# A change to a kernel

A Trainium2 kernel in raw Bass. Each change is traced through the code before it is run; then its result is given, and at the end why.

## The inputs

From the reference program:

~~~python
D_MODEL = 1024
BATCH = 1
SEQ = 256
DEPTH = 1
D_MIX = D_MODEL
HEAD_DIM = 64
G_WIDTH = D_MIX // 4
R_WIDTH = 3 * D_MIX // 8
M_WIDTH = D_MIX - G_WIDTH - R_WIDTH
G_HEADS = G_WIDTH // HEAD_DIM
R_HEADS = R_WIDTH // HEAD_DIM
M_HEADS = M_WIDTH // HEAD_DIM
CHUNK = 128
W_LORA = 64
A_LORA = 64
G_LORA = 128
CONV_K = 3
G_PROJ = 2 * G_WIDTH
R_PROJ = 3 * R_WIDTH + W_LORA + A_LORA + G_LORA
M_PROJ = 4 * M_WIDTH + 4 * M_HEADS
P_IN = G_PROJ + R_PROJ + M_PROJ
N_EXPERTS = 32
TOP_K = 4
D_FF = D_MODEL
SWIGLU_LIMIT = 7.0
SWIGLU_ALPHA = 1.702
MOE_BLOCK = 256
LN_EPS = 1e-5
RWKV_GN_EPS = 64e-5
DEEPNORM_ALPHA = (2 * DEPTH) ** 0.25
DEEPNORM_BETA = (8 * DEPTH) ** -0.25
kernel_name = 'hybrid_gmlp_rwkv7_mlstm_moe_encoder'
~~~

The reference program's inputs, by name, type and shape:

~~~text
x: float32 [1, 256, 1024]
w_in: float32 [1, 1024, 3480]
gmlp_ln_g: float32 [1, 256]
gmlp_ln_b: float32 [1, 256]
gmlp_ws: float32 [1, 4, 128, 128]
gmlp_bs: float32 [1, 4, 128]
rwkv_mu: float32 [1, 2, 1408]
rwkv_w0: float32 [1, 2, 384]
rwkv_w2: float32 [1, 2, 64, 384]
rwkv_a0: float32 [1, 2, 384]
rwkv_a2: float32 [1, 2, 64, 384]
rwkv_g2: float32 [1, 128, 384]
rwkv_k_k: float32 [1, 384]
rwkv_k_a: float32 [1, 384]
rwkv_r_k: float32 [1, 6, 64]
rwkv_ln_g: float32 [1, 384]
rwkv_ln_b: float32 [1, 384]
mlstm_conv_w: float32 [1, 3, 768]
mlstm_conv_b: float32 [1, 768]
mlstm_gate_b: float32 [1, 24]
mlstm_ln_g: float32 [1, 384]
w_out: float32 [1, 1024, 1024]
ln1_g: float32 [1, 1024]
ln1_b: float32 [1, 1024]
router_w: float32 [1, 1024, 32]
router_b: float32 [1, 32]
exp_w1: float32 [1, 32, 1024, 2048]
exp_b1: float32 [1, 32, 2048]
exp_w2: float32 [1, 32, 1024, 1024]
exp_b2: float32 [1, 32, 1024]
ln2_g: float32 [1, 1024]
ln2_b: float32 [1, 1024]
~~~

## The kernel

This version passes the check below. Parts that the changes do not touch are left out, as marked.

~~~python
import numpy as np
import concourse.bass as bass
from concourse import mybir
from contextlib import ExitStack
P = 128
D = 1024
S = 256
KD = D // P
NCH = S // P
HD = 64
RH = 6
RW = RH * HD
NP = RH // 2
GW = 256
NE = 32
TOPK = 4
SLOTS = 64
AHEAD = 8
MAXPASS = S // SLOTS
F = 1024
R0 = 512
M0 = R0 + 3 * RW + 256
PIN = M0 + 4 * RW + 24
LEVELS = (2, 4, 8, 16, 32, 64)
KAPPA = float(np.exp(-0.5))
ALPHA = 2.0 ** 0.25
LN_EPS = 1e-5
GN_EPS = 64e-5
BIG = 1e30
C_ID, C_BONE = 0, 128
C_MASK2 = 256
C_GM = C_MASK2 + 512
C_X2 = C_GM + 2 * len(LEVELS) * P
C_HSEL = C_X2 + 2 * P
C_SELM = C_HSEL + 2
C_ONES = C_SELM + RH * P
C_IOTA = C_ONES + P
NCONST = C_IOTA + P
# ... lines 39 to 45 left out
        before = (row < col) if d == 0 else (row > col)
# ... lines 47 to 62 left out
ROWS = {}
# ... lines 64 to 68 left out
NROWS = _n
T_TILES = ([("C", 0, "v", 2), ("C", 128, "wa", 0), ("C", 256, "gd", 0)]
# ... lines 71 to 73 left out
MU_COL = {"r": 0, "k": 3, "v": 6, "wa": 9, "gd": 10}
NR = 11
NT = len(T_TILES)
PIECES = {"C": (R0 + 1024, 384, 2), "A": (R0, 512, 3), "B": (R0 + 512, 512, 4), "D": (M0, 512, 5),
          "E": (M0 + 512, 256, 0), "F": (M0 + 768, 384, 1), "G": (M0 + 1152, 408, 0), "H": (0, 512, 1)}
FILLS = ((0, 2, 0), (0, 3, 1), (1, 2, 0), (1, 3, 1), (0, 0, 2), (0, 1, 0), (1, 0, 2), (1, 1, 0))
OUT_ORDER = ((0, 1), (5, 6), (7, 2), (3, 4))
TOK_TILES = [(p, c) for p in "FGH" for c in range(NCH)]
def encoder_kernel(nc, t, out, dbg=None):
    f32 = mybir.dt.float32
    i32 = mybir.dt.int32
    ALU = mybir.AluOpType
    ACT = mybir.ActivationFunctionType
    X = mybir.AxisListType.X
    ctx = ExitStack()
    with ctx:
        def sem(name):
            return ctx.enter_context(nc.semaphore(name))
        SLOT = 4096
        ring = ctx.enter_context(nc.sbuf_tensor("ring", [P, 6 * SLOT], f32))
        POOLN = 28620
        pool_t = ctx.enter_context(nc.sbuf_tensor("pool", [P, POOLN], f32))
        bank = [ctx.enter_context(nc.psum_tensor(f"bank{i}", [P, 512], f32)) for i in range(8)]
        npass_i = ctx.enter_context(nc.sbuf_tensor("npass_i", [P, 1], i32))
        top = [0]
        def carve(n):
            o = top[0]
            top[0] += n
            assert top[0] <= POOLN, top[0]
            return o
        def view(o, *shape):
            n = int(np.prod(shape))
            a = pool_t[:, o:o + n]
            names = "abcd"[:len(shape)]
            if len(shape) == 1:
                return a
            return a.rearrange(f"p ({' '.join(names)}) -> p {' '.join(names)}",
                               **{k: v for k, v in zip(names[1:], shape[1:])})
        def rview(slot, o, *shape):
            n = int(np.prod(shape))
            a = ring[:, slot * SLOT + o:slot * SLOT + o + n]
            names = "abcd"[:len(shape)]
            if len(shape) == 1:
                return a
            return a.rearrange(f"p ({' '.join(names)}) -> p {' '.join(names)}",
                               **{k: v for k, v in zip(names[1:], shape[1:])})
        def pview(b, o, *shape):
            n = int(np.prod(shape))
            a = bank[b][:, o:o + n]
            names = "abcd"[:len(shape)]
            if len(shape) == 1:
                return a
            return a.rearrange(f"p ({' '.join(names)}) -> p {' '.join(names)}",
                               **{k: v for k, v in zip(names[1:], shape[1:])})
        def spread(a, n):
            return a.unsqueeze(len(a.shape)).broadcast_to(list(a.shape) + [n])
        cst = view(carve(NCONST), NCONST)
        x_tok = view(carve(2048), NCH, D)
# ... lines 132 to 213 left out
        ln4 = view(o_s, 4, D)
# ... lines 215 to 227 left out
        small = view(carve(32), 32)
        bias = view(carve(F), F)
# ... lines 230 to 241 left out
        bns = view(carve(2 * NCH * 6), NCH, 2, 6)
        mvar = view(carve(4), NCH, 2)
        assert top[0] <= POOLN
        w1s = [rview(q, 0, 2, 2 * F) for q in range(4)]
        w2s = [rview(4 + h, 0, 4, D) for h in range(2)]
# ... lines 247 to 252 left out
        def mask2(d):
            return cst[:, C_MASK2 + 256 * d:C_MASK2 + 256 * d + 256]
        def tri(d, inclusive):
            o = C_MASK2 + 256 * d + P * inclusive
            return cst[:, o:o + P]
        def gmask(d, n):
            o = C_GM + (d * len(LEVELS) + n) * P
            return cst[:, o:o + P]
        def par(name, i):
            return pcol[:, ROWS[name] + i:ROWS[name] + i + 1]
        LNO = {"gg": (0, GW), "gb": (GW, GW), "rg": (2 * GW, RW), "rb": (2 * GW + RW, RW),
# ... lines 264 to 341 left out
        s_slot = [sem(f"slot{q}_loaded") for q in range(6)]
# ... lines 343 to 348 left out
        s_w1 = sem("w1_piece_used")
        s_gsum = sem("gate_half_summed")
        s_hg = sem("gate_half_ready")
        s_hs = sem("gate_sigmoid_done")
        s_ht = sem("hidden_ready")
        s_w2 = sem("w2_piece_used")
        s_yev = sem("expert_out_evacuated")
        s_xsr = sem("token_rows_evacuated")
        s_all = sem("all_experts_combined")
        s_out = sem("out_stored")
        s_fin = sem("x2_ready")
        s_gsel = sem("gate_selection_ready")
        s_zero = sem("zeros_ready")
        s_one = sem("ones_ready")
        s_qk = sem("qk_ready")
        s_gtr2 = sem("tokens_transposed")
        s_htr = sem("hidden_transposed")
        s_htev = sem("hiddenT_evacuated")
        s_hu = sem("up_half_clipped")
        s_hm = sem("gate_half_done")
# ... lines 369 to 373 left out
        s_late2 = sem("ln2_loaded")
# ... lines 375 to 377 left out
        s_var2 = sem("row_variances_ready")
        s_std2 = sem("row_deviations_ready")
# ... lines 380 to 382 left out
        s_dch = sem("dve_step")
        s_ach = sem("act_step")
        s_pch = sem("pool_step")
# ... lines 386 to 388 left out
        ew2 = t["exp_w2"][0].rearrange("e (q p j) n -> e q p j n", p=P, j=4)
        x_d = t["x"][0].rearrange("(c p) d -> p c d", p=P)
        out_d = out[0].rearrange("(c p) d -> p c d", p=P)
        def row_bc(a):
            return a.unsqueeze(0).broadcast_to([P, a.shape[0]])
        block = ctx.enter_context(nc.Block())
        NPAR = 11
        @block.sync
        def _(sp):
            def load_piece(p):
                c0, n, slot = PIECES[p]
                sp.dma_start(rview(slot, 0, KD, n), w_in[:, :, c0:c0 + n]).then_inc(s_piece[p], 16)
            sp.dma_start(x_tok, x_d).then_inc(s_x, 16)
            load_piece("C")
            sp.wait_ge(s_par, 16 * NPAR)
# ... lines 404 to 416 left out
            sp.dma_start(wout[1], w_out[:, :, 512:1024]).then_inc(s_wout, 16)
            def load_slot(e, q, odd):
                if q < 4:
                    src = ew1[e][q]
                    if q < 3 and odd:
                        sp.dma_start(w1x[q], src).then_inc(s_slotx[q], 16)
                    else:
                        sp.dma_start(w1s[q], src).then_inc(s_slot[q], 16)
                else:
                    sp.dma_start(w2s[q - 4], ew2[e][q - 4]).then_inc(s_slot[q], 16)
            def first_parts(e, it, odd):
                for q in range(3):
                    sp.wait_ge(s_w1, it * 4 + (q - 7))
                    load_slot(e, q, odd)
            def last_parts(e, it):
                sp.wait_ge(s_w1, it * 4)
                load_slot(e, 3, False)
                for q in range(4, 6):
                    sp.wait_ge(s_w2, it * 2 + (q - 5))
                    load_slot(e, q, False)
            def from_second(it0):
                with sp.Fori(0, AHEAD // 2) as e2:
                    for odd in range(2):
                        e = e2 * 2 + odd
                        first_parts(e + 2, it0 + e + 2, odd)
                        last_parts(e + 1, it0 + e + 1)
                last_parts(AHEAD + 1, it0 + (AHEAD + 1))
                with sp.Fori(AHEAD // 2, NE // 2 - 1) as e2:
                    for odd in range(2):
                        e = e2 * 2 + odd
                        first_parts(e + 2, it0 + e + 2, odd)
                        last_parts(e + 2, it0 + e + 2)
            sp.wait_ge(s_ot, NP)
            for q in (2, 3, 5):
                load_slot(0, q, False)
            sp.wait_ge(s_grp, 7)
            for i, name in enumerate(("ln1_g", "ln1_b")):
                sp.dma_start(ln4[:, i], row_bc(t[name][0])).then_inc(s_late, 16)
            sp.dma_start(rw, t["router_w"][0].rearrange("(k p) e -> p k e", p=P)).then_inc(s_late, 16)
            sp.dma_start(rb, row_bc(t["router_b"][0])).then_inc(s_late, 16)
            for g in range(2):
                sp.dma_start(bias[NE * g:NE * g + NE], t["exp_b1"][0][:, F * g:F * g + F]).then_inc(s_bias, 16)
            sp.dma_start(bias[2 * NE:3 * NE], t["exp_b2"][0]).then_inc(s_bias, 16)
            load_slot(0, 4, False)
            load_slot(1, 0, True)
# ... lines 462 to 471 left out
            with sp.If(npass > 1):
                with sp.Fori(1, npass) as p:
                    first_parts(0, p * NE, False)
                    last_parts(0, p * NE)
                    first_parts(1, p * NE + 1, True)
                    from_second(p * NE)
            sp.wait_ge(s_gts, npass * NE)
            for i, name in enumerate(("ln2_g", "ln2_b")):
                sp.dma_start(ln4[:, 2 + i], row_bc(t[name][0])).then_inc(s_late2, 16)
            for c in range(NCH):
                sp.wait_ge(s_fin, c + 1)
                sp.dma_start(out_d[:, c], x_tok[:, c]).then_inc(s_out, 16)
            sp.wait_ge(s_out, 16 * NCH)
        @block.scalar
        def _(act):
            A = nc.scalar.activation
            roots = [0]
            achain = [1]
            act.dma_start(cst[:, 0:C_MASK2], t["consts"][:, 0:C_MASK2]).then_inc(s_cst, 16)
            rows = [("mu0", t["rwkv_mu"][0, 0:1]), ("mu1", t["rwkv_mu"][0, 1:2]), ("w0", t["rwkv_w0"][0]),
                    ("a0", t["rwkv_a0"][0]), ("kk", t["rwkv_k_k"]), ("ka", t["rwkv_k_a"]),
                    ("rk", t["rwkv_r_k"].rearrange("l h d -> l (h d)")), ("cw", t["mlstm_conv_w"][0]),
# ... lines 494 to 504 left out
            for g in range(4):
                act.wait_ge(s_xtr, g + 1)
                A(xT[:, 2 * g:2 * g + 2, :], pview(g, 0, 2, S), ACT.Copy).then_inc(s_xev, 1)
            def base_of(i):
                act.wait_ge(s_proj, i + 1)
# ... lines 510 to 512 left out
                if i < NR:
                    if i == 0:
                        act.wait_ge(s_pev, 2)
                    m = MU_COL[kind] + (j if kind in "rkv" else 0)
                    A(base[:, i % 2], bank[i % 4][:, 0:S], ACT.Copy, scale=own[:, m:m + 1]).then_inc(s_base, 1)
                else:
                    A(base[:, i % 2], bank[i % 4][:, 0:S], ACT.Identity, bias=par("cb", j),
                      scale=par("cw", 6 + j)).then_inc(s_base, 1)
            def z_sigmoids(pt):
                act.wait_ge(s_z, pt + 1)
                b = 4 + 2 * (pt % 2)
                for d in range(2):
                    A(sigw[:, pt, d], bank[b][:, S * d:S * d + S], ACT.Sigmoid, bias=par("w0", 3 * d + pt))
                    last = A(icl[:, pt, d], bank[b + 1][:, S * d:S * d + S], ACT.Sigmoid,
                             bias=par("a0", 3 * d + pt))
                last.then_inc(s_sig, 1)
# ... lines 529 to 546 left out
            A(vtok[:, 0], bank[4][:, 0:RW], ACT.Copy)
            A(vtok[:, 1], bank[5][:, 0:RW], ACT.Copy).then_inc(s_vev, 1)
            base_of(15)
            base_of(16)
            act.wait_ge(s_vtr, 2)
            A(gate_r[:, 0], bank[6][:, 0:RW], ACT.Copy)
            A(gate_r[:, 1], bank[7][:, 0:RW], ACT.Copy).then_inc(s_vev, 1)
            act.wait_ge(s_shift, NT)
            A(sgq, qk, ACT.Sigmoid).then_inc(s_silu, 1)
            for j in range(4):
# ... lines 557 to 559 left out
                if piece == "F":
                    A(mv[:, c, :, 0:HD], b[:, 0:RW].rearrange("p (h e) -> p h e", h=RH), ACT.Copy).then_inc(s_base, 1)
                else:
                    A(osig[:, c], b[:, 0:RW], ACT.Sigmoid)
                    A(gt[:, c], b[:, RW:RW + 24], ACT.Copy).then_inc(s_base, 1)
            def inv_root(which):
                roots[0] += 1
                act.wait_ge(s_var, roots[0])
                v = stat[which][1]
                A(v, v, ACT.Ln).then_inc(s_ach, 1)
                achain[0] += 1
                act.wait_ge(s_ach, achain[0])
                A(v, v, ACT.Exp, scale=-0.5).then_inc(s_std, 1)
            def key_scales(pt):
                if pt:
                    act.wait_ge(s_bon, pt)
                A(rrk, rT[:, pt], ACT.Copy, scale=par("rk", pt))
                A(kka, kT[:, pt], ACT.Copy, scale=par("ka", pt)).then_inc(s_ksc, 1)
            def decay_exps(pt):
                act.wait_ge(s_rel, pt + 1)
                A(e_inv, srel, ACT.Exp, scale=KAPPA)
                A(e_inc, srel, ACT.Exp, scale=-KAPPA)
                A(gam[:, pt % 2], gam[:, pt % 2], ACT.Exp, scale=-KAPPA)
                A(s_exc, s_exc, ACT.Exp, scale=-KAPPA).then_inc(s_exp, 1)
# ... lines 584 to 593 left out
            def factors(h):
                act.wait_ge(s_arg, h + 1)
                A(ebuf, ebuf, ACT.Exp, scale=-1.0).then_inc(s_de, 1)
            for pt in range(NP):
# ... lines 598 to 606 left out
                for n in range(len(LEVELS)):
                    for d in range(2):
                        act.wait_ge(s_xn, 12 * pt + 2 * n + d + 1)
                        if n < len(LEVELS) - 1:
                            A(xm[:, d], pview(1 + 4 * d, 0, 4, P), ACT.Copy)
                        A(xmT[:, d], pview(2 + 4 * d, 0, 4, P), ACT.Copy).then_inc(s_xup, 1)
                    if n == 0 and pt:
                        inv_root("r")
                    if n == 1:
                        if pt == 0:
                            act.wait_ge(s_gcol, 1)
                            A(emt, emt, ACT.Exp, scale=-1.0).then_inc(s_gcev, 1)
                        factors(2 * pt)
                        if pt + 1 < NP:
# ... lines 621 to 627 left out
                for step in range(2):
                    for d in range(2):
                        c = d if step == 0 else 1 - d
                        act.wait_ge(s_w, 4 * pt + 2 * step + d + 1)
                        A(wbuf[:, d, c::2], pview(4 * d + 1, 0, 2, HD), ACT.Copy).then_inc(s_wev, 1)
                    for d in range(2):
                        c = d if step == 0 else 1 - d
                        act.wait_ge(s_u, 4 * pt + 2 * step + d + 1)
                        A(ubuf[:, d, c::2], pview(4 * d + 2, 256, 4, HD)[:, c::2], ACT.Copy).then_inc(s_uev, 1)
                    if step == 0:
                        for d in range(2):
# ... lines 639 to 645 left out
                act.wait_ge(s_o, pt + 1)
                A(oT, pview(3, 0, NCH, P), ACT.Copy).then_inc(s_oTe, 1)
            for g in range(3):
                act.wait_ge(s_gT, g + 1)
                A(xT[:, 2 * g:2 * g + 2, :], pview(g, 0, 2, S), ACT.Copy).then_inc(s_gTe, 1)
            inv_root("r")
            act.wait_ge(s_gT, 4)
            A(xT[:, 6:8, :], pview(3, 0, 2, S), ACT.Copy).then_inc(s_gTe, 1)
            def wide_root(n):
                act.wait_ge(s_var2, n)
                v = mvar[:, (n - 1) % 2, 1:2]
                achain[0] += 1
                A(v, v, ACT.Ln).then_inc(s_ach, 1)
                act.wait_ge(s_ach, achain[0])
                A(v, v, ACT.Exp, scale=-0.5).then_inc(s_std2, 1)
            for c in range(NCH):
                wide_root(c + 1)
                for q in range(2):
                    act.wait_ge(s_x1t, 2 * c + q + 1)
                    A(xT[:, 4 * q:4 * q + 4, P * c:P * c + P], pview(2 * c + q, 0, 4, P), ACT.Copy).then_inc(s_x1e, 1)
            act.wait_ge(s_rexp_in, 1)
            for c in range(NCH):
                last = A(gates[:, c], lg[:, c], ACT.Exp, bias=small[:, c:c + 1])
            last.then_inc(s_rexp, 1)
            act.wait_ge(s_gath, 1)
            A(xsr, bank[7][:, :], ACT.Copy).then_inc(s_xsr, 1)
            act.wait_ge(s_gtr2, 1)
            A(xs, pview(7, 0, 4, P), ACT.Copy).then_inc(s_xs, 1)
            act.wait_ge(s_moe, 2)
            npass = act.value_load(npass_i[0:1, 0:1], min_val=1, max_val=MAXPASS)
            with act.Fori(0, npass) as p:
                with act.Fori(0, NE) as e:
                    it = p * NE + e
                    act.wait_ge(s_gts, it + 1)
                    A(gT, bank[6][:, 0:S], ACT.Copy).then_inc(s_gtev, 1)
                    act.wait_ge(s_hg, it + 1)
                    A(sg, hr, ACT.Sigmoid, scale=1.702).then_inc(s_hs, 1)
                    act.wait_ge(s_gath, it + 2)
                    A(xsr, bank[7][:, :], ACT.Copy).then_inc(s_xsr, 1)
                    act.wait_ge(s_htr, it + 1)
                    A(hT, pview(4, 0, 4, P), ACT.Copy).then_inc(s_htev, 1)
                    act.wait_ge(s_gtr2, it + 2)
                    A(xs, pview(7, 0, 4, P), ACT.Copy).then_inc(s_xs, 1)
                    act.wait_ge(s_w2, it * 2 + 2)
                    A(ysb, bank[6][:, :], ACT.Copy).then_inc(s_yev, 1)
            wide_root(3)
            wide_root(4)
        @block.tensor
        def _(pe):
            mm = nc.tensor.matmul
            tr = nc.tensor.transpose
            pe.wait_ge(s_cst, 16)
            pe.wait_ge(s_x, 16)
            for g in range(4):
                for k in range(2):
                    for c in range(NCH):
# ... lines 702 to 711 left out
            def piece_ready(p):
                if p not in loaded:
                    pe.wait_ge(s_piece[p], 16)
                    loaded.append(p)
            def bank_free(i):
                if i >= 4:
                    if i - 4 < NT:
                        pe.wait_ge(s_shift, i - 3)
                    else:
                        pe.wait_ge(s_base, i - 3)
            def t_tile(i):
                p, col, _, _ = T_TILES[i]
                piece_ready(p)
                bank_free(i)
                w = rview(PIECES[p][2], 0, KD, PIECES[p][1])
                for k in range(KD):
                    last = mm(bank[i % 4][:, 0:S], w[:, k, col:col + P], xT[:, k], start=(k == 0), stop=(k == KD - 1))
                last.then_inc(s_proj, 1)
            def tok_tile(j):
                p, c = TOK_TILES[j]
                piece_ready(p)
                bank_free(NT + j)
                n = PIECES[p][1]
                w = rview(PIECES[p][2], 0, KD, n)
                for k in range(KD):
                    last = mm(bank[(NT + j) % 4][:, 0:n], xT[:, k, P * c:P * c + P], w[:, k, :],
                              start=(k == 0), stop=(k == KD - 1))
                last.then_inc(s_proj, 1)
            def z_tiles(pt):
                b = 4 + 2 * (pt % 2)
                if pt == 2:
                    pe.wait_ge(s_sig, 1)
                for d in range(2):
                    mm(bank[b][:, S * d:S * d + S], lora2[0:64, d, P * pt:P * pt + P], wa[0:64], start=True, stop=True)
                for d in range(2):
                    last = mm(bank[b + 1][:, S * d:S * d + S], lora2[64:128, d, P * pt:P * pt + P], wa[64:128],
                              start=True, stop=True)
                last.then_inc(s_z, 1)
# ... lines 750 to 787 left out
            def m_rows(h):
                if h:
                    pe.wait_ge(s_pt, h)
                for d in range(2):
                    last = mm(bank[3][:, S * d:S * d + S], cst[0:RH, C_SELM + P * h:C_SELM + P * h + P],
                              row1[0:RH, d], start=True, stop=True)
                last.then_inc(s_mb, 1)
            def scores(h):
                pe.wait_ge(s_arg, h + 1)
                hp = slice(HD * (h % 2), HD * (h % 2) + HD)
                for sc in range(NCH):
                    last = mm(bank[3][:, S * sc:S * sc + S], qk[hp, 3 + h // 2, P * sc:P * sc + P], qk[hp, h // 2],
                              start=True, stop=True)
                last.then_inc(s_sc, 1)
            def weigh(h):
                pe.wait_ge(s_pt, h + 1)
                pe.wait_ge(s_bev, h // 2 + 1)
                if h:
                    pe.wait_ge(s_hn, h)
                nd = pview(7, 0, 2, NCH, 65)
                for d, c, parts in ((0, 0, ((0, 0),)), (0, 1, ((0, P), (1, S))),
                                    (1, 0, ((0, 0), (1, P))), (1, 1, ((1, S),))):
                    for n, (sc, col) in enumerate(parts):
                        last = mm(nd[:, d, c], pbuf[:, d, col:col + P], mv[:, sc, h], start=(n == 0),
                                  stop=(n == len(parts) - 1))
                last.then_inc(s_pv, 1)
            def gate_cols():
                pe.wait_ge(s_grow, 2)
                for kind, r in ((0, row3), (1, row0)):
                    for d in range(2):
                        for c in range(NCH):
                            i = 12 * (2 * kind + d) + RH * c
                            tr(bank[7][:, i:i + RH], r[0:RH, d, P * c:P * c + P], ident[0:RH, 0:RH])
            def scans_turned(pt):
                pe.wait_ge(s_oTe, pt + 1)
                pe.wait_ge(s_hn, 2 * pt + 2)
                for c in range(NCH):
                    last = tr(bank[7][:, P * c:P * c + P], oT[:, c], ident)
                last.then_inc(s_ot, 1)
            def bonus_sums(pt):
                if pt:
                    pe.wait_ge(s_oev, pt)
                pe.wait_ge(s_bon, pt + 1)
                for c in range(NCH):
                    last = mm(bank[7][:, 64 + 2 * c:66 + 2 * c], bon[:, pt, P * c:P * c + P], hsel, start=True, stop=True)
                last.then_inc(s_bs, 1)
# ... lines 834 to 900 left out
                def v_of(c, h):
                    return vtok[:, c, HD * (2 * pt + h):HD * (2 * pt + h) + HD]
# ... lines 903 to 947 left out
            for g, (ka, kb) in enumerate(OUT_ORDER):
                pe.wait_ge(s_grp, 7 if g == 3 else 6)
                for n, k in enumerate((ka, kb)):
                    for c in range(NCH):
# ... lines 952 to 991 left out
            mm(bank[5][:, 2 * NE:3 * NE], ones, msk[:, 0], start=True, stop=False)
            mm(bank[5][:, 2 * NE:3 * NE], ones, msk[:, 1], start=False, stop=True).then_inc(s_pos, 1)
            def gather_rows():
                for c in range(NCH):
                    for hf in range(2):
                        last = mm(bank[7][SLOTS * hf:SLOTS * hf + SLOTS, :], sel[:, c], x_tok[:, c, 512 * hf:512 * hf + 512],
                                  start=(c == 0), stop=(c == NCH - 1))
                last.then_inc(s_gath, 1)
            def gather_turn(n):
                pe.wait_ge(s_xsr, n)
                for j in range(4):
                    o = 256 * (j // 2) + j % 2
                    last = tr(pview(7, 0, 4, P)[:, j], xsr[:, o:o + 255:2], ident)
                last.then_inc(s_gtr2, 1)
            def combine(c, stop):
                for hf in range(2):
                    hp = slice(SLOTS * hf, SLOTS * hf + SLOTS)
                    last = mm(bank[2 * c + hf][:, :], gT[hp, P * c:P * c + P], ysb[hp, :], start=False, stop=stop,
                              skip_group_check=True)
                return last
            def bias_rows(n):
                for g in range(n):
                    gp = slice(NE * g, NE * g + NE)
                    for hf in range(2):
                        last = mm(bank[4 + g][SLOTS * hf:SLOTS * hf + SLOTS, :], esel[gp],
                                  bias[gp, 512 * hf:512 * hf + 512], start=True, stop=False)
                return last
            def expert(it, turn, odd):
                pe.wait_ge(s_xs, it + 1)
                for q in range(4):
                    if q < 3:
                        pe.wait_ge((s_slotx if odd else s_slot)[q], turn * 16 + 16)
                    else:
                        pe.wait_ge(s_slot[q], it * 16 + 16)
                    w = w1x[q] if odd and q < 3 else w1s[q]
                    for g in range(2):
                        for k in (2 * q, 2 * q + 1):
                            lhs = xs[:, k % 4, SLOTS * (k // 4):SLOTS * (k // 4) + SLOTS]
                            for hf in range(2):
                                hp = slice(SLOTS * hf, SLOTS * hf + SLOTS)
                                o = F * g + 512 * hf
                                last = mm(bank[4 + g][hp, :], lhs, w[:, k % 2, o:o + 512], start=False,
                                          stop=(k == KD - 1))
                        if q == 3 and g == 0:
                            last.then_inc(s_gsum, 1)
                    last.then_inc(s_w1, 1)
                    if q == 0:
                        pe.wait_ge(s_yev, it + 1)
                        for c in range(NCH):
                            combine(c, False)
                    if q == 1:
                        pe.wait_ge(s_gsel, it + 1)
                        for c in range(NCH):
                            last = tr(bank[6][:, P * c:P * c + P], gsel[:, c], ident)
                        last.then_inc(s_gts, 1)
                pe.wait_ge(s_sel, it + 2)
                gather_rows()
                pe.wait_ge(s_ht, it + 1)
                for j in range(4):
                    last = tr(pview(4, 0, 4, P)[:, j], hr[:, j:j + 509:4], ident)
                last.then_inc(s_htr, 1)
                gather_turn(it + 2)
                pe.wait_ge(s_esel, it + 2)
                pe.wait_ge(s_gtev, it + 1)
                pe.wait_ge(s_htev, it + 1)
                bias_rows(3).then_inc(s_esu, 1)
                for k in range(KD):
                    if k % 4 == 0:
                        pe.wait_ge(s_slot[4 + k // 4], it * 16 + 16)
                    for hf in range(2):
                        last = mm(bank[6][SLOTS * hf:SLOTS * hf + SLOTS, :],
                                  hT[:, k % 4, SLOTS * (k // 4):SLOTS * (k // 4) + SLOTS],
                                  w2s[k // 4][:, k % 4, 512 * hf:512 * hf + 512], start=False, stop=(k == KD - 1))
                    if k % 4 == 3:
                        last.then_inc(s_w2, 1)
            pe.wait_ge(s_sel, 1)
            gather_rows()
            gather_turn(1)
            pe.wait_ge(s_bias, 48)
            pe.wait_ge(s_zero, 1)
            pe.wait_ge(s_moe, 2)
            pe.wait_ge(s_esel, 1)
            bias_rows(2).then_inc(s_esu, 1)
            npass = pe.value_load(npass_i[0:1, 0:1], min_val=1, max_val=MAXPASS)
            with pe.Fori(0, npass) as p:
                with pe.Fori(0, NE // 2) as e2:
                    for odd in range(2):
                        expert(p * NE + e2 * 2 + odd, p * (NE // 2) + e2, odd)
            pe.wait_ge(s_yev, npass * NE + 1)
            for c in range(NCH):
                combine(c, True).then_inc(s_all, 1)
        @block.gpsimd
        def _(pool):
            nc.gpsimd.memset(hst, 0.0)
            nc.gpsimd.memset(mv[:, :, :, HD:HD + 1], 1.0).then_inc(s_one, 1)
            pool.wait_ge(s_piece["B"], 16)
            for k, src in (("gg", "gmlp_ln_g"), ("gb", "gmlp_ln_b"), ("rg", "rwkv_ln_g"), ("rb", "rwkv_ln_b"),
                           ("mg", "mlstm_ln_g")):
                o, n = LNO[k]
                pool.dma_start(lnb[:, o:o + n], row_bc(t[src][0])).then_inc(s_lnb, 16)
            def mask_factors(h):
                pool.wait_ge(s_de, h + 1)
                for d in range(2):
                    diag = ebuf[:, d].rearrange("p (b t) -> p b t", b=3)[:, 0::2]
                    last = nc.gpsimd.tensor_tensor(diag, diag, tri(d, 1).unsqueeze(1).broadcast_to([P, 2, P]), ALU.mult)
                last.then_inc(s_dm, 1)
            for pt in range(NP):
                for d in range(2):
                    pool.wait_ge(s_prev, 8 * pt + 2 + 2 * d)
                    m = mpT[:, d, :, 0:P]
                    nc.gpsimd.tensor_tensor(m, m, ident.unsqueeze(1).broadcast_to([P, 4, P]), ALU.add).then_inc(s_pch, 1)
                    pool.wait_ge(s_pch, 2 * pt + d + 1)
                    x2 = cst[:, C_X2 + P * d:C_X2 + P * d + P]
                    nc.gpsimd.tensor_tensor(xmT[:, d], m, x2.unsqueeze(1).broadcast_to([P, 4, P]), ALU.mult).then_inc(s_gps, 1)
                mask_factors(2 * pt)
                mask_factors(2 * pt + 1)
            pool.wait_ge(s_grp, 7)
            nc.gpsimd.memset(gT, 0.0).then_inc(s_zero, 1)
            nc.gpsimd.memset(ysb, 0.0).then_inc(s_yev, 1)
        @block.vector
        def _(dve):
            steps = [0]
            norms = [0]
            V = nc.vector
            def link(ins):
                steps[0] += 1
                ins.then_inc(s_dch, 1)
                dve.wait_ge(s_dch, steps[0])
            def norm_a(which, a, tmp, w, eps):
                g = a.shape[1]
                mean, var = stat[which][0][:, 0:g], stat[which][1][:, 0:g]
                link(V.tensor_reduce(mean, a, X, ALU.add))
                link(V.tensor_scalar(mean, mean, 1.0 / w, None, ALU.mult))
                link(V.tensor_tensor(a, a, spread(mean, w), ALU.subtract))
                link(V.tensor_tensor(tmp, a, a, ALU.mult))
                link(V.tensor_reduce(var, tmp, X, ALU.add))
                V.tensor_scalar(var, var, 1.0 / w, eps, ALU.mult, ALU.add).then_inc(s_var, 1)
            def norm_b(which, a, w):
                norms[0] += 1
                dve.wait_ge(s_std, norms[0])
                g = a.shape[1]
                link(V.tensor_tensor(a, a, spread(stat[which][1][:, 0:g], w), ALU.mult))
            def flat(a):
                return a.rearrange("p c h e -> p (c h) e")
            def rows(key, pt):
                o = LNO[key][0] + P * pt
                return wide(lnb[:, o:o + P], 2)
            def wide(a, n):
                return a.unsqueeze(1).broadcast_to([P, n] + list(a.shape[1:]))
# ... lines 1141 to 1146 left out
            link(V.scalar_tensor_tensor(own, m0, -1.0, m1, ALU.mult, ALU.subtract))
            V.tensor_scalar(own, own, 1.0, None, ALU.add).then_inc(s_pev, 1)
            def shifted(i):
                dve.wait_ge(s_base, i + 1)
# ... lines 1151 to 1172 left out
            kkf = kk.rearrange("p a s -> p (a s)")
            V.tensor_scalar(kkf[:, 0:512], bank[6][:, :], 1e-24, None, ALU.max).then_inc(s_kmx, 1)
            V.tensor_scalar(kkf[:, 512:768], bank[7][:, 0:S], 1e-24, None, ALU.max).then_inc(s_kmx, 1)
            for i in range(13, NT):
                shifted(i)
# ... lines 1178 to 1181 left out
            def prep_scan(pt):
                dve.wait_ge(s_sig, pt + 1)
                for d in range(2):
                    for c in range(NCH):
                        o = srel[:, d, P * c:P * c + P]
                        i = sigw[:, pt, d, P * c:P * c + P]
                        if d:
                            o, i = o[:, ::-1], i[:, ::-1]
                        last = V.tensor_tensor_scan(o, ones, i, 0.0, ALU.mult, ALU.add)
                link(last)
            def prep_relative(pt):
                s4 = srel.rearrange("p d (c t) -> p d c t", c=NCH)
                V.tensor_scalar(sref[:, 0], s4[:, 0, :, P - 1], 0.5, None, ALU.mult)
                link(V.tensor_scalar(sref[:, 1], s4[:, 1, :, 0], 0.5, None, ALU.mult))
                V.tensor_tensor(gam[:, pt % 2], sref[:, :, 0], sref[:, :, 1], ALU.add)
                sf = srel.rearrange("p d (c t) -> p (d c) t", c=NCH)
                link(V.tensor_tensor(sf, sf, spread(sref.rearrange("p d c -> p (d c)"), P), ALU.subtract))
                V.tensor_tensor(s_exc, srel, sigw[:, pt], ALU.subtract).then_inc(s_rel, 1)
            def prep_keys(pt):
                dve.wait_ge(s_ksc, pt + 1)
                link(V.scalar_tensor_tensor(tmpk, icl[:, pt], -1.0, wide(kka, 2), ALU.add, ALU.mult))
                link(V.tensor_tensor(kdir, tmpk, wide(kT[:, pt], 2), ALU.add))
                link(V.tensor_tensor(kds, kdir[:, 0], kdir[:, 1], ALU.add))
                V.tensor_tensor(bon[:, pt], rrk, kds, ALU.mult).then_inc(s_bon, 1)
                link(V.tensor_tensor(tmpk, icl[:, pt], wide(kk[:, pt], 2), ALU.mult))
# ... lines 1207 to 1211 left out
                def by_chunk(a):
                    return a.rearrange("p d (c t) -> p d c t", c=NCH)
# ... lines 1214 to 1258 left out
            def gmlp_out():
                dve.wait_ge(s_gmix, 1)
                for g in range(4):
                    last = V.scalar_tensor_tensor(grp[:, :, HD * g:HD * g + HD], pview(3, P * g, NCH, HD), par("bs", g),
                                                  gel[:, :, HD * g:HD * g + HD], ALU.add, ALU.mult)
                last.then_inc(s_grp, 1)
            def args(h):
                dve.wait_ge(s_mb, h + 1)
                if h:
                    dve.wait_ge(s_pt, h)
                for d, col, sc, t0, n in ((0, 0, 0, 0, S), (0, S, 1, P, P), (1, 0, 0, 0, P), (1, P, 1, 0, S)):
                    last = V.tensor_scalar(ebuf[:, d, col:col + n], bank[3][:, S * d + t0:S * d + t0 + n],
                                           gcolm[:, d, sc, h:h + 1], 0.0, ALU.subtract, ALU.max)
                last.then_inc(s_arg, 1)
            def weights(h):
                dve.wait_ge(s_sc, h + 1)
                dve.wait_ge(s_dm, h + 1)
                if h:
                    dve.wait_ge(s_pv, h)
                for d, col, src, n in ((0, 0, 0, S), (0, S, S + P, P), (1, 0, 0, P), (1, P, S, S)):
                    last = V.tensor_tensor(pbuf[:, d, col:col + n], ebuf[:, d, col:col + n], bank[3][:, src:src + n], ALU.mult)
                last.then_inc(s_pt, 1)
# ... lines 1281 to 1294 left out
            def scans_out(pt):
                dve.wait_ge(s_ot, pt + 1)
                V.tensor_copy(orw, pview(7, 0, NCH, 2, HD)).then_inc(s_oev, 1)
                dve.wait_ge(s_oev, pt + 1)
            def mlstm_norm_b(pt):
                norm_b("m", flat(hm), HD)
                h2 = hm.rearrange("p c h e -> p c (h e)")
                link(V.tensor_tensor(h2, h2, rows("mg", pt), ALU.mult))
                V.tensor_tensor(grp[:, :, GW + RW + P * pt:GW + RW + P * pt + P], h2, osig[:, :, P * pt:P * pt + P],
                                ALU.mult).then_inc(s_grp, 1)
            def rwkv_norm_b(pt):
                norm_b("r", flat(orw), HD)
                o2 = orw.rearrange("p c h e -> p c (h e)")
                link(V.tensor_tensor(o2, o2, rows("rg", pt), ALU.mult))
                link(V.tensor_tensor(o2, o2, rows("rb", pt), ALU.add))
                link(V.tensor_tensor(sq, vtok[:, :, P * pt:P * pt + P].rearrange("p c (h e) -> p c h e", h=2),
                                     spread(bsum[:, :, 2 * pt:2 * pt + 2], HD), ALU.mult))
                link(V.tensor_tensor(o2, o2, sq.rearrange("p (c h) e -> p c (h e)", c=NCH), ALU.add))
                V.tensor_tensor(grp[:, :, GW + P * pt:GW + P * pt + P], o2, gate_r[:, :, P * pt:P * pt + P],
                                ALU.mult).then_inc(s_grp, 1)
# ... lines 1315 to 1375 left out
            rwkv_norm_b(NP - 1)
            def layer_norm(c, which, src):
                a = [x_tok[:, c, 512 * hf:512 * hf + 512] for hf in range(2)]
                for hf in range(2):
                    last = V.bn_stats(bns[:, c, hf], src[hf])
                link(last)
                link(V.bn_aggr(mvar[:, c], bns[:, c].rearrange("p a b -> p (a b)")))
                V.tensor_scalar(mvar[:, c, 1:2], mvar[:, c, 1:2], LN_EPS, None, ALU.add).then_inc(s_var2, 1)
                for hf in range(2):
                    last = V.scalar_tensor_tensor(a[hf], src[hf], mvar[:, c, 0:1],
                                                  ln4[:, 2 * which, 512 * hf:512 * hf + 512], ALU.subtract, ALU.mult)
                link(last)
                dve.wait_ge(s_std2, 2 * which + c + 1)
                return V.scalar_tensor_tensor(x_tok[:, c], x_tok[:, c], mvar[:, c, 1:2], ln4[:, 2 * which + 1],
                                              ALU.mult, ALU.add)
            dve.wait_ge(s_late, 16 * 4)
            for c in range(NCH):
                dve.wait_ge(s_mix, 2 * c + 2)
                for hf in range(2):
                    xh = x_tok[:, c, 512 * hf:512 * hf + 512]
                    last = V.scalar_tensor_tensor(xh, xh, ALPHA, bank[4 + 2 * c + hf][:, :], ALU.mult, ALU.add)
                link(last)
                layer_norm(c, 0, [x_tok[:, c, 0:512], x_tok[:, c, 512:1024]]).then_inc(s_x1, 1)
            iota = cst[:, C_IOTA:C_IOTA + P]
            V.tensor_scalar(al_id, ident, ALPHA, None, ALU.mult).then_inc(s_al, 1)
            link(V.memset(hot[0:3 * NE], 0.0))
            for i in range(MAXPASS):
                for g in range(3):
                    gp = slice(NE * g, NE * g + NE)
                    o = NE * i + (g == 2)
                    last = V.tensor_copy(hot[gp, o:o + NE], ident[gp, gp])
            link(last)
            V.tensor_scalar(esel[0:3 * NE], ones[0:3 * NE, 0:SLOTS], hot[0:3 * NE, 0:1], None, ALU.mult).then_inc(s_esel, 1)
            dve.wait_ge(s_lg, 1)
            link(V.tensor_tensor(lg, pview(4, 0, NCH, NE), wide(rb, NCH), ALU.add))
# ... lines 1411 to 1413 left out
            v4 = mx[:, :, TOPK - 1:TOPK].broadcast_to([P, NCH, NE])
            V.tensor_scalar(small[:, 0:2], mx[:, :, 0], -1.0, None, ALU.mult).then_inc(s_rexp_in, 1)
            V.tensor_tensor(mgt, lg, v4, ALU.is_gt)
            link(V.tensor_tensor(meq, lg, v4, ALU.is_equal))
# ... lines 1418 to 1443 left out
            link(V.memset(gatex[:, :, NE * MAXPASS:], 0.0))
            V.tensor_reduce(small[:, 12:13], bank[5][:, 2 * NE:3 * NE], X, ALU.max).then_inc(s_moe, 1)
            dve.wait_ge(s_moe, 1)
            link(V.tensor_scalar(small[:, 16:17], small[:, 12:13], float(SLOTS), None, ALU.is_gt))
            for i in range(2, MAXPASS):
                link(V.scalar_tensor_tensor(small[:, 16:17], small[:, 12:13], float(SLOTS * i), small[:, 16:17],
                                            ALU.is_gt, ALU.add))
            V.tensor_scalar(npass_i[:, :], small[:, 16:17], 1.0, None, ALU.add).then_inc(s_moe, 1)
            dve.wait_ge(s_moe, 2)
            npass = dve.value_load(npass_i[0:1, 0:1], min_val=1, max_val=MAXPASS)
            with dve.Fori(0, npass) as p:
                with dve.Fori(0, NE) as e:
                    it = p * NE + e
                    dve.wait_ge(s_w1, it * 4 + 1)
                    for c in range(NCH):
                        last = V.tensor_scalar(gsel[:, c], iota, posm[:, c, bass.ds(it, 1)],
# ... lines 1460 to 1468 left out
                    dve.wait_ge(s_gsum, it + 1)
                    V.tensor_scalar(hr, bank[4][:, :], 7.0, None, ALU.min).then_inc(s_hg, 1)
                    dve.wait_ge(s_w1, it * 4 + 4)
                    V.tensor_scalar(ur, bank[5][:, :], 7.0, -7.0, ALU.min, ALU.max).then_inc(s_hu, 1)
                    dve.wait_ge(s_hs, it + 1)
                    V.tensor_tensor(hr, hr, sg, ALU.mult).then_inc(s_hm, 1)
                    dve.wait_ge(s_hu, it + 1)
                    dve.wait_ge(s_hm, it + 1)
                    V.scalar_tensor_tensor(hr, ur, 1.0, hr, ALU.add, ALU.mult).then_inc(s_ht, 1)
            dve.wait_ge(s_late2, 32)
            for c in range(NCH):
                dve.wait_ge(s_all, c + 1)
                layer_norm(c, 1, [bank[2 * c + hf][:, :] for hf in range(2)]).then_inc(s_fin, 1)
_INS = ["x", "w_in", "gmlp_ln_g", "gmlp_ln_b", "gmlp_ws", "gmlp_bs", "rwkv_mu", "rwkv_w0", "rwkv_w2", "rwkv_a0",
        "rwkv_a2", "rwkv_g2", "rwkv_k_k", "rwkv_k_a", "rwkv_r_k", "rwkv_ln_g", "rwkv_ln_b", "mlstm_conv_w",
        "mlstm_conv_b", "mlstm_gate_b", "mlstm_ln_g", "w_out", "ln1_g", "ln1_b", "router_w", "router_b",
        "exp_w1", "exp_b1", "exp_w2", "exp_b2", "ln2_g", "ln2_b"]
DEBUG = False
def kernel(**inputs):
    import concourse.bacc as bacc
    from concourse.bass_utils import run_bass_kernel_spmd
    nc = bacc.Bacc("TRN2", target_bir_lowering=False, num_devices=1)
    f32 = mybir.dt.float32
    arrays, t = {}, {}
    for name in _INS:
        a = np.ascontiguousarray(inputs[name])
        arrays[f"in_{name}"] = a
        t[name] = nc.dram_tensor(f"in_{name}", a.shape, mybir.dt.from_np(a.dtype), kind="ExternalInput").ap()
    arrays["in_consts"] = constants()
    t["consts"] = nc.dram_tensor("in_consts", (P, NCONST), f32, kind="ExternalInput").ap()
    out = nc.dram_tensor("out", (1, S, D), f32, kind="ExternalOutput").ap()
    dbg = {"grp": nc.dram_tensor("dbg_grp", (S, D), f32, kind="ExternalOutput").ap()} if DEBUG else None
# ... lines 1501 to 1504 left out
~~~

## The check

Each version is built for the chip and then run in the instruction-level simulator with its race detector on. The run must end, and the outputs must be finite and agree with the reference within bounds. A version can fail by a data race, a semaphore race, a deadlock, NaN or inf, wrong values, a read of memory that it has not written, or a refusal by the build. The simulator fills memory that was never written with NaN and refuses most reads of bytes that still belong to an earlier tile.

## Change 1, to the kernel above

~~~diff
--- before.py
+++ after.py
@@ -356,7 +356,11 @@
         s_xsr = sem("token_rows_evacuated")
         s_all = sem("all_experts_combined")
         s_out = sem("out_stored")
-        s_fin = sem("x2_ready")
+        s_fin = sem("x2_half_ready")
+        s_cen = sem("last_half_centred")
+        s_finp = sem("last_x2_half_ready")
+        s_eps = sem("epsilon_ready")
+        s_end = sem("last_w2_rows_loaded")
         s_gsel = sem("gate_selection_ready")
         s_zero = sem("zeros_ready")
         s_one = sem("ones_ready")
@@ -434,6 +438,14 @@
                 for q in range(4, 6):
                     sp.wait_ge(s_w2, it * 2 + (q - 5))
                     load_slot(e, q, False)
+            def final_parts(e, it):
+                sp.wait_ge(s_w1, it * 4)
+                load_slot(e, 3, False)
+                sp.wait_ge(s_w2, it * 2 - 1)
+                load_slot(e, 4, False)
+                sp.wait_ge(s_w2, it * 2)
+                sp.dma_start(w2s[1][:, 0:2], ew2[e][1][:, 0:2]).then_inc(s_slot[5], 16)
+                sp.dma_start(w2s[1][:, 2:4], ew2[e][1][:, 2:4]).then_inc(s_end, 16)
             def from_second(it0):
                 with sp.Fori(0, AHEAD // 2) as e2:
                     for odd in range(2):
@@ -441,11 +453,15 @@
                         first_parts(e + 2, it0 + e + 2, odd)
                         last_parts(e + 1, it0 + e + 1)
                 last_parts(AHEAD + 1, it0 + (AHEAD + 1))
-                with sp.Fori(AHEAD // 2, NE // 2 - 1) as e2:
+                with sp.Fori(AHEAD // 2, NE // 2 - 2) as e2:
                     for odd in range(2):
                         e = e2 * 2 + odd
                         first_parts(e + 2, it0 + e + 2, odd)
                         last_parts(e + 2, it0 + e + 2)
+                first_parts(NE - 2, it0 + (NE - 2), 0)
+                last_parts(NE - 2, it0 + (NE - 2))
+                first_parts(NE - 1, it0 + (NE - 1), 1)
+                final_parts(NE - 1, it0 + (NE - 1))
             sp.wait_ge(s_ot, NP)
             for q in (2, 3, 5):
                 load_slot(0, q, False)
@@ -478,10 +494,14 @@
             sp.wait_ge(s_gts, npass * NE)
             for i, name in enumerate(("ln2_g", "ln2_b")):
                 sp.dma_start(ln4[:, 2 + i], row_bc(t[name][0])).then_inc(s_late2, 16)
-            for c in range(NCH):
-                sp.wait_ge(s_fin, c + 1)
-                sp.dma_start(out_d[:, c], x_tok[:, c]).then_inc(s_out, 16)
-            sp.wait_ge(s_out, 16 * NCH)
+            for n in range(4):
+                if n < 3:
+                    sp.wait_ge(s_fin, n + 1)
+                else:
+                    sp.wait_ge(s_finp, 1)
+                c, cols = n // 2, slice(512 * (n % 2), 512 * (n % 2) + 512)
+                sp.dma_start(out_d[:, c, cols], x_tok[:, c, cols]).then_inc(s_out, 16)
+            sp.wait_ge(s_out, 16 * 4)
         @block.scalar
         def _(act):
             A = nc.scalar.activation
@@ -688,8 +708,17 @@
                     A(xs, pview(7, 0, 4, P), ACT.Copy).then_inc(s_xs, 1)
                     act.wait_ge(s_w2, it * 2 + 2)
                     A(ysb, bank[6][:, :], ACT.Copy).then_inc(s_yev, 1)
-            wide_root(3)
-            wide_root(4)
+            nc.scalar.preload_act_table_set("natural_log_exp_and_others")
+            act.wait_ge(s_eps, 1)
+            for c in range(NCH):
+                act.wait_ge(s_var2, NCH + c + 1)
+                v = mvar[:, c, 1:2]
+                A(small[:, 22 + c:23 + c], mvar[:, c, 0:1], ACT.Copy, scale=-1.0).then_inc(s_ach, 1)
+                A(v, v, ACT.Ln, bias=small[:, 20:21]).then_inc(s_ach, 1)
+                achain[0] += 2
+                act.wait_ge(s_ach, achain[0])
+                A(v, v, ACT.Exp, scale=-0.5).then_inc(s_std2, 1)
+            A(x_tok[:, 1, 512:1024], bank[3][:, :], ACT.Identity, bias=small[:, 23:24]).then_inc(s_cen, 1)
         @block.tensor
         def _(pe):
             mm = nc.tensor.matmul
@@ -1003,12 +1032,13 @@
                     o = 256 * (j // 2) + j % 2
                     last = tr(pview(7, 0, 4, P)[:, j], xsr[:, o:o + 255:2], ident)
                 last.then_inc(s_gtr2, 1)
-            def combine(c, stop):
+            def combine(c, stop, done=None):
                 for hf in range(2):
                     hp = slice(SLOTS * hf, SLOTS * hf + SLOTS)
                     last = mm(bank[2 * c + hf][:, :], gT[hp, P * c:P * c + P], ysb[hp, :], start=False, stop=stop,
                               skip_group_check=True)
-                return last
+                    if done is not None:
+                        last.then_inc(done, 1)
             def bias_rows(n):
                 for g in range(n):
                     gp = slice(NE * g, NE * g + NE)
@@ -1016,7 +1046,7 @@
                         last = mm(bank[4 + g][SLOTS * hf:SLOTS * hf + SLOTS, :], esel[gp],
                                   bias[gp, 512 * hf:512 * hf + 512], start=True, stop=False)
                 return last
-            def expert(it, turn, odd):
+            def expert(it, turn, odd, final):
                 pe.wait_ge(s_xs, it + 1)
                 for q in range(4):
                     if q < 3:
@@ -1058,6 +1088,8 @@
                 for k in range(KD):
                     if k % 4 == 0:
                         pe.wait_ge(s_slot[4 + k // 4], it * 16 + 16)
+                    if final is not None and k == 6:
+                        pe.wait_ge(s_end, final)
                     for hf in range(2):
                         last = mm(bank[6][SLOTS * hf:SLOTS * hf + SLOTS, :],
                                   hT[:, k % 4, SLOTS * (k // 4):SLOTS * (k // 4) + SLOTS],
@@ -1074,12 +1106,14 @@
             bias_rows(2).then_inc(s_esu, 1)
             npass = pe.value_load(npass_i[0:1, 0:1], min_val=1, max_val=MAXPASS)
             with pe.Fori(0, npass) as p:
-                with pe.Fori(0, NE // 2) as e2:
+                with pe.Fori(0, NE // 2 - 1) as e2:
                     for odd in range(2):
-                        expert(p * NE + e2 * 2 + odd, p * (NE // 2) + e2, odd)
+                        expert(p * NE + e2 * 2 + odd, p * (NE // 2) + e2, odd, None)
+                expert(p * NE + (NE - 2), p * (NE // 2) + (NE // 2 - 1), 0, None)
+                expert(p * NE + (NE - 1), p * (NE // 2) + (NE // 2 - 1), 1, p * 16 + 16)
             pe.wait_ge(s_yev, npass * NE + 1)
             for c in range(NCH):
-                combine(c, True).then_inc(s_all, 1)
+                combine(c, True, s_all)
         @block.gpsimd
         def _(pool):
             nc.gpsimd.memset(hst, 0.0)
@@ -1108,6 +1142,13 @@
             pool.wait_ge(s_grp, 7)
             nc.gpsimd.memset(gT, 0.0).then_inc(s_zero, 1)
             nc.gpsimd.memset(ysb, 0.0).then_inc(s_yev, 1)
+            xe = x_tok[:, 1, 512:1024]
+            pool.wait_ge(s_late2, 32)
+            pool.wait_ge(s_std2, 2 * NCH)
+            pool.wait_ge(s_cen, 1)
+            nc.gpsimd.scalar_tensor_tensor(xe, xe, mvar[:, 1, 1:2], ln4[:, 2, 512:1024], ALU.mult, ALU.mult).then_inc(s_pch, 1)
+            pool.wait_ge(s_pch, 2 * NP + 1)
+            nc.gpsimd.tensor_tensor(xe, xe, ln4[:, 3, 512:1024], ALU.add).then_inc(s_finp, 1)
         @block.vector
         def _(dve):
             steps = [0]
@@ -1398,6 +1439,7 @@
                 layer_norm(c, 0, [x_tok[:, c, 0:512], x_tok[:, c, 512:1024]]).then_inc(s_x1, 1)
             iota = cst[:, C_IOTA:C_IOTA + P]
             V.tensor_scalar(al_id, ident, ALPHA, None, ALU.mult).then_inc(s_al, 1)
+            V.memset(small[:, 20:21], LN_EPS).then_inc(s_eps, 1)
             link(V.memset(hot[0:3 * NE], 0.0))
             for i in range(MAXPASS):
                 for g in range(3):
@@ -1476,9 +1518,30 @@
                     dve.wait_ge(s_hm, it + 1)
                     V.scalar_tensor_tensor(hr, ur, 1.0, hr, ALU.add, ALU.mult).then_inc(s_ht, 1)
             dve.wait_ge(s_late2, 32)
-            for c in range(NCH):
-                dve.wait_ge(s_all, c + 1)
-                layer_norm(c, 1, [bank[2 * c + hf][:, :] for hf in range(2)]).then_inc(s_fin, 1)
+            halves = [(c, hf) for c in range(NCH) for hf in range(2)]
+            for n, (c, hf) in enumerate(halves):
+                dve.wait_ge(s_all, n + 1)
+                last = V.bn_stats(bns[:, c, hf], bank[n][:, :])
+                if hf:
+                    link(last)
+                    V.bn_aggr(mvar[:, c], bns[:, c].rearrange("p a b -> p (a b)")).then_inc(s_var2, 1)
+            def centred_half(n):
+                c, cols = n // 2, slice(512 * (n % 2), 512 * (n % 2) + 512)
+                dve.wait_ge(s_var2, NCH + c + 1)
+                steps[0] += 1
+                V.scalar_tensor_tensor(x_tok[:, c, cols], bank[n][:, :], mvar[:, c, 0:1], ln4[:, 2, cols], ALU.subtract,
+                                       ALU.mult).then_inc(s_dch, 1)
+                return steps[0]
+            def scaled_half(n, centred_at):
+                c, cols = n // 2, slice(512 * (n % 2), 512 * (n % 2) + 512)
+                dve.wait_ge(s_dch, centred_at)
+                dve.wait_ge(s_std2, NCH + c + 1)
+                V.scalar_tensor_tensor(x_tok[:, c, cols], x_tok[:, c, cols], mvar[:, c, 1:2], ln4[:, 3, cols], ALU.mult,
+                                       ALU.add).then_inc(s_fin, 1)
+            at = [centred_half(n) for n in range(2)]
+            scaled_half(0, at[0])
+            scaled_half(1, at[1])
+            scaled_half(2, centred_half(2))
 _INS = ["x", "w_in", "gmlp_ln_g", "gmlp_ln_b", "gmlp_ws", "gmlp_bs", "rwkv_mu", "rwkv_w0", "rwkv_w2", "rwkv_a0",
         "rwkv_a2", "rwkv_g2", "rwkv_k_k", "rwkv_k_a", "rwkv_r_k", "rwkv_ln_g", "rwkv_ln_b", "mlstm_conv_w",
         "mlstm_conv_b", "mlstm_gate_b", "mlstm_ln_g", "w_out", "ln1_g", "ln1_b", "router_w", "router_b",
~~~

### Trace

1. Hunks in order.
   - Semaphores: `s_cen`, `s_finp`, `s_eps`, `s_end` are added.
   - SP: `final_parts` splits the last `w2s[1]` load. The Fori end becomes `NE // 2 - 2`, with experts 30 and 31 peeled. The output goes out as four half stores.
   - ACT: a table preload, new root code on `small` columns 20, 22 and 23, and a centred write of `x_tok[:, 1, 512:1024]` from bank 3.
   - PE: `combine` takes `done`, `expert` takes `final`, and the last expert pair is peeled.
   - Pool: two operations on the last half.
   - DVE: an epsilon memset, and a layer norm 2 tail by halves over banks 0 to 3.

2. SP loop coverage. The second Fori runs e2 = 4..13, so e = 8..27 and `e + 2` = 10..29. The peeled calls load 30 with odd 0 and 31 with odd 1. The old loop reached 31, so no expert is lost or doubled, and parity picks `w1s` for 30 and `w1x` for 31. The q-gates are the old formulas: `it * 4 + (q - 7)`, `it * 4`, `it * 2 - 1` and `it * 2`. The first pass's call is in omitted lines, but `from_second` serves every printed later pass.

3. Can the split load be read too early? For expert 31 in pass 0, `s_slot[5]` reaches 31 * 16 + 16 = 512 when rows j = 0, 1 land. PE waits for 512 at k = 4, and k = 4, 5 use k % 4 = 0, 1. At k = 6 it waits `s_end` >= 16, and k = 6, 7 use j = 2, 3. In pass 1 the wait is 32, after the second increment of 16. `ew2[e][1][:, 0:2]` is [P, 2, D], as is `w2s[1][:, 0:2]`.
   Each in-flight half has its own semaphore, which matters because the Trainium skill (DMA bandwidth and descriptors) warns that two DMAs sharing one semaphore can fill each other's count. The next overwrite of `w2s[1]` waits `s_w2` for the full earlier use, after PE has passed `s_end`.

4. PE peeling. Fori e2 = 0..14 gives experts 0..29. The peeled calls have turn `p * 16 + 15`. Expert 30 waits `s_slot[q]` >= 256 in pass 0, the sixteenth even load. Expert 31 waits `s_slotx[q]` for 256 likewise. All other waits, `s_end` apart, use `it`, so values continue unbroken.
   The loop calls of `combine` ignore its lost return value. The tail passes `s_all`, with one increment after each of banks 0, 1, 2, 3.

5. Does DVE meet PE in a bank? `dve.wait_ge(s_all, n + 1)` precedes `bn_stats` on `bank[n]`. At n = 0 PE may be writing bank 1 only. At n = 3 the count is 4 and PE has finished. Each increment sits on the matmul that completes its bank.

6. The statistics. Layer norm 1 leaves `s_var2` = 2 and `s_std2` = 2. The new `bn_aggr` raises `s_var2` to 3 for c = 0 and 4 for c = 1. ACT waits 3 then 4, and `centred_half` waits 3, 3, 4. Within a pair, `link(last)` waits for the second `bn_stats` before `bn_aggr`, as `layer_norm` does; the increments follow on one FIFO engine.
   Could ACT's in-place Ln disturb DVE? ACT writes `mvar[:, c, 1:2]`. `centred_half` reads `mvar[:, c, 0:1]`, and `bn_aggr` for c = 1 writes only row 1. The bytes are disjoint.

7. ACT chain. Each c adds two increments to `s_ach` and 2 to `achain[0]`, then waits for the total before Exp. Its previous total was balanced at each `wide_root`, so the wait needs both Copy and Ln. It therefore also covers `small[:, 23:24]`, read as bias by the Identity operation. That bias is minus the mean, giving x - mean. `small[:, 20:21]` comes from the DVE memset, and `act.wait_ge(s_eps, 1)` stands before it is read.
   Could columns 20, 22 or 23 be overwritten? The printed lines use 0, 1, 12 and 16; lines 1418 to 1443 are not shown, and no printed line touches 20. The width of 32 holds all. Epsilon is now added inside Ln through the bias, so Exp with -0.5 yields the same inverse root.

8. Bank 3 has two readers, DVE `bn_stats` at n = 3 and ACT Identity. The PSUM notes in the Trainium skill make even read against read on one bank and quadrant a collision. ACT reaches the Identity operation only after `s_var2` >= 4, raised by `bn_aggr`, itself behind the link on the bank 3 statistics. DVE afterwards reads banks 0, 1, 2 only. No overlap follows.

9. Is `x_tok[:, 1, 512:1024]` still wanted when ACT writes it? Its last reader is `gather_rows` in expert 31. ACT waited `s_gath` for that gather in its own last trip. DVE halves 0, 1, 2 write elsewhere. The same ordering reaches DVE through `s_all`, since matmuls complete in order.

10. DVE tail. With s the current step count, `centred_half` gives s+1 and s+2, and the scaled halves wait those. Half 2 gives and waits s+3. The `s_std2` waits are 3, 3, 4. `s_fin` rises 1, 2, 3 in the order SP stores halves 0, 1, 2. The arithmetic is (x - mean) * gain * root + bias.

11. Pool tail. `s_pch` had 2 * NP = 6 increments; the new operation makes 7, which is the wait. Before it come `s_late2` >= 32 for both `ln4` rows, `s_std2` >= 4 for the root and `s_cen` for the data. All operands are SBUF, so GpSimd's PSUM ban is not touched. (x - mean) * root * gain, then + bias, is right. Is `nc.gpsimd.scalar_tensor_tensor` accepted on this engine? The Trainium skill does not say; printed Pool code computes only with `memset` and `tensor_tensor`. This stays an unproved build risk, as does `preload_act_table_set`; the set named does hold both exp and ln.

12. Can the tail hang? SP needs `s_gts` = npass * NE, then loads `ln4`. DVE and Pool need that load, ACT needs `s_var2`, and Pool needs ACT. SP's last waits are `s_fin` 1..3 and `s_finp` 1. No producer waits for an output store. Four stores total 64 on `s_out`, which matches `16 * 4`.

13. No ordering, counting or value fault follows from the printed lines. The riskiest new access is ACT's read of bank 3 and write of the last half, closed by `act.wait_ge(s_var2, NCH + c + 1)` at 4. What remains is a possible build refusal of the Pool instruction or the preload, and an unseen use of `small` column 20. The forecast is a pass.

Verdict before the run: it passes the check (chance of passing: 82 in 100).

### Result

The version was refused by the build.

~~~text
ValueError: I-3027: Engine Pool is invalid for TensorScalarPtr instruction. Must be DVE. A scalar_tensor_tensor runs only on the Vector engine (DVE), and the compiler refuses the program. Use nc.vector.scalar_tensor_tensor
  line 1564, in kernel: encoder_kernel(nc, t, out, dbg)
  line 1117, in encoder_kernel: @block.gpsimd
  line 1149, in _: nc.gpsimd.scalar_tensor_tensor(xe, xe, mvar[:, 1, 1:2], ln4[:, 2, 512:1024], ALU.mult, ALU.mult).then_inc(s_pch, 1)
~~~

## Trying a fix

Step 11 left open whether Pool accepts `scalar_tensor_tensor`; error I-3027 at line 1149 answers no, since TensorScalarPtr must be DVE. The repair needs the same two products from `tensor_tensor`, Pool's printed form, with `mvar[:, 1, 1:2]` broadcast and one more `s_pch` wait; no other printed Pool line uses that call.

~~~diff
--- before.py
+++ after.py
@@ -1147,6 +1147,8 @@
             pool.wait_ge(s_std2, 2 * NCH)
             pool.wait_ge(s_cen, 1)
-            nc.gpsimd.scalar_tensor_tensor(xe, xe, mvar[:, 1, 1:2], ln4[:, 2, 512:1024], ALU.mult, ALU.mult).then_inc(s_pch, 1)
+            nc.gpsimd.tensor_tensor(xe, xe, mvar[:, 1, 1:2].broadcast_to([P, 512]), ALU.mult).then_inc(s_pch, 1)
             pool.wait_ge(s_pch, 2 * NP + 1)
+            nc.gpsimd.tensor_tensor(xe, xe, ln4[:, 2, 512:1024], ALU.mult).then_inc(s_pch, 1)
+            pool.wait_ge(s_pch, 2 * NP + 2)
             nc.gpsimd.tensor_tensor(xe, xe, ln4[:, 3, 512:1024], ALU.add).then_inc(s_finp, 1)
         @block.vector
~~~

Pool now runs three `tensor_tensor` operations: root, gain, bias. `s_pch` stands at 6 before them, so the waits are 7 and 8, each for the write that the next operation reads. The broadcast follows the printed form on `mx`. The remaining risks are a fault that the refusal hid, such as the table preload in a later build stage or a left-out use of the new `small` columns. A pass is likely. Chance of passing: 87 in 100.

The patched version passed the check.

The run confirms that the build accepts the three Pool `tensor_tensor` calls with the broadcast root, and that outputs and waits hold in the simulator; the patched version was not run on a chip. The patch cures the fault. It gives up the fused call for one more Pool operation and wait. Issuing the fused call on `V` is another place, untried, but puts that work on DVE.

## Why change 1 failed

The rule that decides the case is in the build's message: a `scalar_tensor_tensor` runs only on the Vector engine. No semaphore value, shape or byte count enters into it. Before the change these lines were protected because `layer_norm` issued both of its `scalar_tensor_tensor` calls on `V`, and the printed Pool block computed with `memset` and `tensor_tensor` alone.

On a chip. The build refuses this version, so no program exists and nothing reaches a chip.

The trace in hindsight. Step 11 asked the right question, "Is `nc.gpsimd.scalar_tensor_tensor` accepted on this engine?", and left it open. Step 13 named a possible build refusal again, gave it too little weight and forecast a pass. The printed code gave a warning: every printed compute call in the old Pool block is a `memset` or a `tensor_tensor`, while each printed `scalar_tensor_tensor` is issued on `V`. That is only a hint; the rule itself is the message's.

Step 11 also set `preload_act_table_set` beside it as an equal risk. The patched version leaves that call in place and passes, so it builds. The writes to `small` columns 20, 22 and 23 also stay in the patched version, and the check found no fault in them.

Step 5 is too narrow where it says that at n = 0 "PE may be writing bank 1 only". The tail calls of `combine` hold no wait on DVE, so PE may be in bank 1, 2 or 3 while DVE reads bank 0. Its conclusion stands, because `s_all` >= n + 1 means that PE has finished with `bank[n]`.

Step 9 says ACT waited for the expert 31 gather "in its own last trip", which `act.wait_ge(s_gath, it + 2)` bears out. In the failing version, the recounts of 7 on `s_pch`, 64 on `s_out`, and 3 and 4 on `s_var2` agree with the code.

To carry over. When a change issues on the Pool engine an instruction that the passing kernel issues only on DVE, check first whether that engine accepts the form: `scalar_tensor_tensor` is refused on Pool, while `tensor_tensor` as this kernel issues it there, `ALU.mult` or `ALU.add` on float32 SBUF operands, builds.
